# A change to a kernel

A Trainium2 kernel in raw Bass. Each change is traced through the code before it is run; then its result is given, and at the end why.

## The inputs

From the reference program:

~~~python
D_MODEL = 1024
BATCH = 1
SEQ = 512
DEPTH = 2
CHUNK = 64
HEAD_DIM = 64
ROT_DIM = HEAD_DIM // 4
ROPE_THETA = 500000.0
N_HEADS_A = 6
N_HEADS_B = 5
N_HEADS_C = 5
WIDTH_A = N_HEADS_A * HEAD_DIM
WIDTH_B = N_HEADS_B * HEAD_DIM
WIDTH_C = N_HEADS_C * HEAD_DIM
MIX_WIDTH = WIDTH_A + WIDTH_B + WIDTH_C
IDX_HEADS = 8
IDX_DIM = 64
TOPK_MAX = 256
PREV_CHUNKS = 8
BAND = (PREV_CHUNKS + 1) * CHUNK
REL_CLIP = 128
Q_BLOCK = 128
N_BRANCH = 3
FFN_HIDDEN = -(-8 * D_MODEL // (3 * 256)) * 256
RMS_EPS = 1e-6
FORGET_BIAS_LO = 2.0
FORGET_BIAS_HI = 6.0
SPLIT_SIZES = (WIDTH_A, WIDTH_A, WIDTH_A, IDX_HEADS * IDX_DIM, IDX_DIM, IDX_HEADS,
               3 * WIDTH_B, 3 * WIDTH_C, N_HEADS_C, N_BRANCH * D_MODEL)
IN_WIDTH = sum(SPLIT_SIZES)
CTX_LEN = 256
GRID_W = 64
POOL_WIDTH = 512
POOL_WINDOWS = (2, 4, 8, 16)
POOL_GROUPS = len(POOL_WINDOWS)
POOL_GC = POOL_WIDTH // POOL_GROUPS
N_HEADS = 4
V_DIM = 2 * HEAD_DIM
QK_WIDTH = N_HEADS * 2 * HEAD_DIM
ROPE_BASE = 10000.0
def setup_inputs(seed=0):
    out = dict(first_inputs(seed))
    for name, value in second_inputs(seed + 1).items():
        if name != "x":
            out[name + "_2"] = value
    return out
def setup_inputs(seed=0):
    import zlib
    import numpy as np
    out = dict(_drawn_inputs(seed))
    spreads = {}
    factors = {'ada_b': 3.679,
     'norm1_g': 4.099,
     'rel_bias': 3.373,
     'g_mix_2': 7.047,
     'g_mlp_2': 3.836,
     'lam_q2_2': 5.216,
     'g_subln_2': 8.0}
    for name, (base, spread) in spreads.items():
        noise = np.random.default_rng([zlib.crc32(name.encode()), seed]).standard_normal(out[name].shape)
        drawn = base * np.exp(spread * noise) if base else spread * noise
        out[name] = __import__('jax').numpy.asarray(drawn.astype(out[name].dtype))
    for name, factor in factors.items():
        out[name] = (out[name] * factor).astype(out[name].dtype)
    return out
~~~

## The kernel

This version passes the check below. Parts that the changes do not touch are left out, as marked.

~~~python
from contextlib import ExitStack
import numpy as np
import concourse.bass as bass
from concourse import mybir
from concourse.alu_op_type import AluOpType as ALU
F32 = mybir.dt.float32
F32R = mybir.dt.float32r
BF16 = mybir.dt.bfloat16
I32 = mybir.dt.int32
ACT = mybir.ActivationFunctionType
AX = mybir.AxisListType
P = 128
D = 1024
KT = D // P
T = 512
TT = T // P
TC = 256
TA = TC + T
HD = 64
# ... lines 20 to 34 left out
INW = OG + 3 * D
FFN = -(-8 * D // 768) * 256
TILE_OF = {("A", "q"): 0, ("A", "k"): 3, ("A", "v"): 6, ("B", "q"): 14, ("B", "k"): 16, ("B", "v"): 18,
           ("C", "q"): 20, ("C", "k"): 23, ("C", "v"): 26}
TQI, TKI, NT = 9, 13, 29
# ... lines 40 to 45 left out
DFF = 4 * D
# ... lines 47 to 65 left out
    def up(self, *key):
        self.value += self.step
        self.counts[key] = self.value
        return self.sem, self.step
    def note(self, *key):
        self.counts[key] = self.value
    def at(self, *key):
        return self.sem, self.counts.get(key, self.step)
class Map:
    def __init__(self, nc, at):
        self.nc, self.at = nc, at
# ... lines 77 to 91 left out
    for L in range(DEPTH):
# ... lines 93 to 125 left out
def steps2(head, last):
    return sum(STEPS2[kind] + (0 if last or kind not in "qu" else 4) for kind, m in TILES2[head])
def fill_steps(stage):
    return sum(1 if which == "fcol" else KT for _, which, _ in FILL[stage])
def fill_banks(stage):
    n = 0
    for item in FILL[stage]:
        yield *item, FILL_BANKS[stage][n % len(FILL_BANKS[stage])]
# ... lines 134 to 142 left out
def pace(steps, total, slots):
    done = 0
    for i in range(slots):
# ... lines 146 to 151 left out
        yield
def rows_of(w, r0, kt, c0, cols):
    return w[r0:r0 + kt * P].rearrange("(k p) c -> p k c", p=P)[:, :, c0:c0 + cols]
def slab_order(a):
# ... lines 156 to 162 left out
    def matrix(key, w, c0, cols, kt=KT, r0=0):
        order.append((key, kt, cols, [(slice(0, kt), slice(0, cols), P, rows_of(w, r0, kt, c0, cols))]))
    ada("start")
    for l in range(DEPTH):
# ... lines 167 to 200 left out
        for jj in range(KT // 2):
            for br in range(3):
                matrix((l, "gate", jj, br), wi, NT * P + br * D + jj * 256, 256)
            for br in range(3):
                order.append(((l, "branch", jj, br), 3, 256,
                              [(slice(n, n + 1), slice(0, 256), (p0, p0 + rows),
                                a["w_branch"][l][r0:r0 + rows, jj * 256:jj * 256 + 256].rearrange("(k p) c -> p k c", k=1))
                               for n, (r0, (t, p0, rows)) in enumerate(zip(BRANCH_START[3 * br:3 * br + 3], BRANCH[br]))]))
# ... lines 209 to 221 left out
    for L in range(DEPTH):
# ... lines 223 to 237 left out
        for chunk in range(DFF // D):
            for i in range(5):
                if i < 4:
                    matrix((L, "up2", chunk, i), a["w_mlp1_2"][L], chunk * D + i * 256, 256)
# ... lines 242 to 248 left out
            for i in range(4):
                matrix((L, "down2", chunk, i), a["w_mlp2_2"][L], i * 256, 256, r0=chunk * D)
    return order
def program(nc, counts, a):
# ... lines 253 to 262 left out
    ident, perm, meanm, dup, dupperm, sel = (cst[:, n, :] for n in range(6))
    eps = top.take("eps", [P, 1])
# ... lines 265 to 329 left out
    k_t = att2.take("k2", [P, NH2, TA])
# ... lines 331 to 346 left out
    bank = [psum[:, 512 * n:512 * n + 512] for n in range(8)]
# ... lines 348 to 354 left out
    for n, (key, kt, cols, pieces) in enumerate(order):
# ... lines 356 to 365 left out
    meaned, swapped, scored, turned = (signal(n) for n in ("squares_summed", "swapped", "scored", "turned"))
    weighted, aside = signal("values_weighted"), signal("aside_done")
    moved, squared, rooted, h_hi = (signal(n) for n in ("moved_out", "squared", "rooted", "h_rounded"))
    ada_moved, probs, probt_out, biased = (signal(n) for n in ("ada_row_out", "probabilities", "prob_t_out", "bias_made"))
    o_hi, hid_hi, act_misc = signal("o_rounded"), signal("hidden_rounded"), signal("act_aside")
    paired, inverted, scaled, h_lo = (signal(n) for n in ("squares_paired", "inverted", "scaled", "h_split"))
# ... lines 372 to 377 left out
        at = 0 if work.shape[-1] == TA else TC
# ... lines 379 to 397 left out
    def sync_engine():
        for n, (key, kt, cols, pieces) in enumerate(order):
# ... lines 400 to 413 left out
    def gpsimd_engine():
        used = [None, None]
        for n, (key, kt, cols, pieces) in enumerate(order):
# ... lines 417 to 423 left out
            for half, (c0, c1) in enumerate(((0, kt // 2 * cols), (kt // 2 * cols, size))):
# ... lines 425 to 430 left out
    def tensor_engine():
        free = [dve_misc.at("init")] * 8
        tensor.wait_ge(*loaded["const"].at())
        tensor.wait_ge(*loaded["negsel"].at())
        def ada_steps(name, l=None):
# ... lines 436 to 452 left out
            for rnd, slots in enumerate(rounds):
                for c, (layer, j) in enumerate(slots):
# ... lines 455 to 468 left out
                    yield
                free[bk] = ada_moved.at(*slots[-1])
            columns(len(rounds) - 1)
            yield
# ... lines 473 to 476 left out
        def product(out, stationary, moving, first, last, shared=False):
# ... lines 478 to 502 left out
        def wide(keys, w, h, cuts, banks):
# ... lines 504 to 506 left out
            for k in range(KT):
# ... lines 508 to 512 left out
                for n, key in enumerate(keys):
# ... lines 514 to 519 left out
        def sums(segs, work, which, l):
            for s, (x0, x1, h0, m) in enumerate(segs):
# ... lines 522 to 524 left out
                tensor.matmul(bank[bk][:, 0:n], meanm, part_of(work, 0, x0, x1), start=True, stop=False)
            for s, (x0, x1, h0, m) in enumerate(segs):
                bk, n = 7 - s, x1 - x0
                tensor.wait_ge(*squared.at(which, l, s, KT - 1))
                tensor.matmul(bank[bk][:, 0:n], meanm, part_of(work, 1, x0, x1), start=False,
                              stop=True).then_inc(*meaned.up(which, l, s))
# ... lines 531 to 541 left out
        def sum_of(which, l, s, n, bk, work, x0, x1):
            tensor.wait_ge(*free[bk])
            tensor.wait_ge(*paired.at(which, l, s, KT - 2))
            tensor.matmul(bank[bk][:, 0:n], meanm, part_of(work, 0, x0, x1), start=True, stop=False)
            tensor.wait_ge(*squared.at(which, l, s, KT - 1))
            tensor.matmul(bank[bk][:, 0:n], meanm, part_of(work, 1, x0, x1), start=False,
                          stop=True).then_inc(*meaned.up(which, l, s))
# ... lines 549 to 562 left out
        def tile1(l, kind, which, c, bk):
# ... lines 564 to 572 left out
            for k in range(KT):
# ... lines 574 to 586 left out
                yield
# ... lines 588 to 601 left out
        def fill1(l, stage):
            for kind, which, c, bk in fill_banks(stage):
                if which == "fcol":
                    forget_columns(l, bk)
                    yield
                else:
                    yield from tile1(l, kind, which, c, bk)
# ... lines 609 to 659 left out
        def top(l):
            steps = ada_steps("rope", l)
            turns = iter(ROPE_ORDER)
            for n, (kind, which, c, bk) in enumerate(fill_banks("top")):
                for k, _ in enumerate(tile1(l, kind, which, c, bk)):
# ... lines 665 to 740 left out
        def branches(l):
            for jj in range(KT // 2):
# ... lines 743 to 749 left out
                for br in range(3):
# ... lines 751 to 753 left out
                    for q in range(2):
                        bk = 2 + 3 * q + br
                        tensor.wait_ge(*free[bk])
                        for n, (t, p0, rows) in enumerate(BRANCH[br]):
# ... lines 758 to 765 left out
        def residual(key, l, h, segs, ready, i0=0):
            last = len(segs) == 1
            cuts = [(h0, h0 + x1 - x0) for x0, x1, m, h0 in segs]
            for i in range(i0, 4):
# ... lines 770 to 772 left out
                for c in range(2):
# ... lines 774 to 776 left out
                    for s, bk in enumerate(banks):
# ... lines 778 to 803 left out
                attend(l, kind)
            branches(l)
            residual(("out",), l, (yh, yl), [(TC, TA, 0, 0)], {k: [o_lo.at(l, "y", k)] for k in range(KT)})
            norm([(TC, TA, 0, 0)], work_out, "norm2", l)
            feed(l)
        def attend2(L, last, segs, value_tile, swap2):
            units = units2(last)
            per = len(units) // NH2
            ring, held = 0, {}
            def scores(u):
                n, t, nk, _ = units[u]
                if u % per == 0:
                    for part in (1, 2):
                        tensor.wait_ge(*moved.at(L, "in2", part, n))
                        tensor.wait_ge(*roped.at(L, "2", part, n))
                for bk in range(3):
                    tensor.wait_ge(*free[bk])
                if nk > 512:
                    cuts = [(0, 512, nk), (1, 256, nk), (0, 0, 512), (1, 0, 256)]
                else:
                    cuts = [(0, 0, nk), (1, 0, nk)]
                for m, c0, c1 in cuts:
                    if (m, c0, nk) == (1, 0, TA):
                        tensor.wait_ge(*scored.at(L, "2s", u))
                    at = m * max(nk, 512) + c0
                    ins = tensor.matmul(psum[:, at:at + c1 - c0], q_t[HD * m:HD * m + HD, n, t * P:t * P + P],
                                        k_t[HD * m:HD * m + HD, n, c0:c1], start=True, stop=True)
                    if (m, c0) == (0, 512):
                        ins.then_inc(*scored.up(L, "2s", u))
                ins.then_inc(*scored.up(L, "2", u))
                free[0] = free[1] = free[2] = probs.at(L, "2", u)
            def turn(u, j0):
                n, t, nk, _ = units[u]
                q, j1 = u % 2, min(j0 + 4, nk // P)
                if j0 >= j1:
                    return
                tensor.wait_ge(*normed.at(L, "2", u))
                tensor.wait_ge(*free[6])
                for j in range(j0, j1):
                    ins = tensor.transpose(bank[6][:, (j - j0) * P:(j - j0) * P + P], prob2[:, q, j * P:j * P + P], ident)
                ins.then_inc(*turned.up(L, "2", u, j0))
                turned.note(L, "2", u)
                free[6] = probt_out.at(L, "2", u, j0)
            def values(u):
                n, t, nk, is_tok = units[u]
                o = (t - 2) * P if is_tok else t * P
                if u % per == 0 and n % 2 == 0:
                    tensor.wait_ge(*moved.at(L, "v2", n // 2, TA // P - 1))
                tensor.wait_ge(*probt_out.at(L, "2", u))
                if o == 0:
                    tensor.wait_ge(*free[7])
                for j in range(nk // P):
                    ins = tensor.matmul(bank[7][:, o:o + P], v_n[:, j, n * P:n * P + P], probt2[:, j * P:j * P + P],
                                        start=j == 0, stop=j == nk // P - 1)
                ins.then_inc(*weighted.up(L, "2", u))
                if t == TA // P - 1 or (not is_tok and t == 1):
                    free[7] = moved.at(L, "o2", n, is_tok)
# ... lines 861 to 873 stand in the diff
            def pool_out(g):
                nonlocal ring
                tensor.wait_ge(*loaded["pool"].at(L))
                tensor.wait_ge(*dve_misc.at(L, "centred", g))
                for s, (c0, c1) in enumerate(segs):
                    o, bk = PAD if c0 == 0 else 3 * PAD, 3 + ring % 3
                    ring += 1
                    tensor.wait_ge(*free[bk])
                    tensor.matmul(bank[bk][:, 0:c1 - c0], w_pool[:, g, :], u_t[:, g, o + c0:o + c1], start=True,
                                  stop=True).then_inc(*aside.up(L, "pool", g, s))
                    free[bk] = moved.at(L, "pool", g)
            def pool_last(s):
                if s < len(segs):
                    c0, c1 = segs[s]
                    o = PAD if c0 == 0 else 3 * PAD
                    tensor.wait_ge(*dve_misc.at(L, "centred", 0))
                    tensor.wait_ge(*free[6])
                    tensor.matmul(bank[6][:, 0:c1 - c0], w_pool[:, 0, :], u_t[:, 0, o + c0:o + c1], start=True,
                                  stop=True).then_inc(*aside.up(L, "pool", 0, s))
                    free[6] = moved.at(L, "pool", 0, s)
            def out_part(i, k):
                if k == OUT2_ORDER[0]:
                    held["out2", i] = split_slab((L, "out2", i))
                    tensor.wait_ge(*second_half.pop(KT // 2))
                    for n in (2 * i, 2 * i + 1):
                        for c0, c1 in segs:
                            tensor.wait_ge(*free[out2_place(n, c0)[0]])
                hi, lo = held["out2", i]
                tensor.wait_ge(*o_lo.at(L, "2", k))
                for c in range(2):
                    n = 2 * i + c
                    for c0, c1 in reversed(segs):
                        bk, at = out2_place(n, c0)
                        ins = product(bank[bk][:, at:at + c1 - c0], (hi[:, k, c * P:c * P + P], lo[:, k, c * P:c * P + P]),
                                      (gh[:, k, c0:c1], gl[:, k, c0:c1]), k == OUT2_ORDER[0] and not at,
                                      k == OUT2_ORDER[-1] and c0 + at > 0, c0 == 0)
                    if k == OUT2_ORDER[-1]:
                        ins.then_inc(*tile.up(L, "out2", n))
                        for s, (c0, c1) in enumerate(reversed(segs)):
                            free[out2_place(n, c0)[0]] = summed.at(L, "out2", n, s)
                if k == OUT2_ORDER[-1]:
                    tile.note("slab", L, "out2", i)
            def extra(n):
                nonlocal ring
                late = []
                for kind, m in TILES2[n]:
                    if kind == "p":
                        pool_out(m)
                        yield
                    elif kind == "end":
                        for step in range(STEPS2["end"]):
                            if step == 0:
                                pool_out(1)
                            if step in (5, 6):
                                pool_last(6 - step)
                            if step in OUT2_AT:
                                out_part(0, OUT2_AT[step])
                            yield
                    elif kind == "v":
                        w = split_slab((L, "v2", m))
                        for c in range(TA // P):
                            for step in value_tile(m, c, w, 3 + ring % 3):
                                if late:
                                    swap2(*late.pop())
                                yield
                            ring += 1
                        tile.note("slab", L, "v2", m)
                    else:
# ... lines 942 to 946 left out
                        for c0, c1 in (TOK, CTX) if kind == "k" else reversed(segs):
# ... lines 948 to 950 left out
                            for k in range(KT):
# ... lines 952 to 963 left out
                                if c0 or k % 2:
                                    yield
# ... lines 966 to 987 left out
        def second_layer(L):
            last = L == DEPTH - 1
            def value_tile(half, n, w, bk):
                hi, lo = w
                tensor.wait_ge(*free[bk])
                for k in range(KT):
# ... lines 994 to 1000 left out
                    if k % 2:
                        yield
            def swap2(part, n, bk):
                swap((q_t, k_t)[part - 1][:, n, TC:TA], T, bk, (L, "2", part, n), perm2,
# ... lines 1005 to 1029 left out
            for chunk in range(DFF // D):
# ... lines 1031 to 1034 left out
                for i in range(4):
# ... lines 1036 to 1039 left out
                    for c in range(2):
# ... lines 1041 to 1046 left out
                        for s, bk in enumerate(banks):
                            free[bk] = hid_lo.at(L, "2", chunk, n, s)
                    tile.note("slab", L, "up2", chunk, i)
                if chunk in (0, DFF // D - 1):
# ... lines 1051 to 1061 left out
        for L in range(DEPTH):
# ... lines 1063 to 1071 left out
    def scalar_engine():
# ... lines 1073 to 1075 left out
        for m, name in enumerate(("c_cols", "c2_cols", "cctx_cols")):
# ... lines 1077 to 1085 left out
        def ada_steps(name, l=None):
            bk, cols = ADA_BANKS[name]
            for r, slots in enumerate(ada_rounds(ADA[name if l is None else (name, l)])):
                for _ in slots:
                    yield
# ... lines 1091 to 1094 left out
            yield
# ... lines 1096 to 1098 left out
        def square(k, segs, work, which, l, ready):
            for s, (x0, x1, h0, m) in enumerate(segs):
# ... lines 1101 to 1103 left out
                scale = gf1[:, k:k + 1] if (which, l, s) == ("in1", 0, 0) else 1.0
                scalar.activation(part_of(work, 1 + (k + 1) % 2 if k else 0, x0, x1), X[:, k, x0:x1],
                                  ACT.Square, scale=scale).then_inc(*squared.up(which, l, s, k))
        def root(segs, which, l):
            for s, (x0, x1, h0, m) in enumerate(segs):
                mean = bank[7 - s][:, 0:x1 - x0]
                scalar.wait_ge(*meaned.at(which, l, s))
                scalar.activation(mean, mean, ACT.Sqrt, bias=eps[:, 0:1]).then_inc(*rooted.up(which, l, s))
        def enter_root():
            scalar.wait_ge(*meaned.at("final1", None, 0))
            scalar.activation(log1, bank[2][:, :], ACT.Ln, bias=eps[:, 0:1]).then_inc(*act_misc.up("log1"))
            scalar.wait_ge(*act_misc.at("log1"))
            scalar.activation(inverse1, log1, ACT.Exp, scale=-1.0).then_inc(*act_misc.up("inverse1"))
            scalar.wait_ge(*dve_misc.at("mean2"))
            scalar.activation(bank[7][:, :], bank[7][:, :], ACT.Ln, bias=eps[:, 0:1]).then_inc(*act_misc.up("log2"))
            scalar.wait_ge(*dve_misc.at("log12"))
            scalar.activation(bank[7][:, :], bank[7][:, :], ACT.Exp, scale=-0.5).then_inc(*rooted.up("in1", 0, 0))
        def norm(segs, which, l, hi):
# ... lines 1122 to 1128 left out
            for k in range(KT):
                for s, (x0, x1, h0, m) in enumerate(segs):
                    scalar.wait_ge(*scaled.at(which, l, s, k))
                    scalar.activation(hi[:, k, h0:h0 + x1 - x0], bank[4 + n % 2][:, 0:x1 - x0], ACT.Identity,
                                      bias=col[:, 1, k, m:m + 1]).then_inc(*h_hi.up(which, l, s, k))
                    n += 1
        def index(l):
            qi = [val[:].rearrange("p n c -> p (n c)")[:, T * n:T * n + T] for n in range(3)] + [frow[:, 0, :]]
            relu, ki = soft[:, 3:5, :], soft[:, 5, :]
            def move_query(n, bk):
                scalar.wait_ge(*tile.at(l, "qi", n))
                scalar.activation(qi[n], bank[bk][:, :], ACT.Identity,
                                  bias=bt[:, TQI + n:TQI + n + 1]).then_inc(*moved.up(l, "qi", n))
# ... lines 1142 to 1145 left out
            scalar.activation(ki, bank[2][:, :], ACT.Identity, bias=bt[:, TKI:TKI + 1]).then_inc(*moved.up(l, "ki"))
            scalar.activation(z, bank[2][heads_c, :], ACT.Identity, bias=bt[heads_c, TKI:TKI + 1]).then_inc(*moved.up(l, "f"))
# ... lines 1148 to 1164 left out
        def move_tile1(l, kind, which, c, bk):
            key = fill_key(l, kind, which, c)
            scalar.wait_ge(*tile.at(*key))
            if kind == "gate":
                scalar.activation(gate_place(0, c), halved(bk), ACT.Identity,
                                  bias=bg[:, c // 2 * KT + c % 2:c // 2 * KT + c % 2 + 1]).then_inc(*moved.up(*key))
            elif which == "q":
                scalar.activation(queries(kind, c), bank[bk][:, :], ACT.Identity, bias=bq[:, KINDS.index(kind), c:c + 1],
                                  scale=HD ** -0.5).then_inc(*moved.up(*key))
            elif which == "k":
                t0 = TILE_OF[kind, "k"] + c
                scalar.activation(keys(kind, c), bank[bk][:, :], ACT.Identity,
                                  bias=bt[:, t0:t0 + 1]).then_inc(*moved.up(*key))
            else:
# ... lines 1179 to 1185 left out
                scalar.activation(staged(kind, c), bank[bk][:, :], ACT.Identity,
                                  bias=bt[:, t0:t0 + 1]).then_inc(*moved.up(*key))
# ... lines 1188 to 1192 left out
        def forget_log(l):
            scalar.wait_ge(*dve_misc.at(l, "absf"))
            scalar.activation(F, F, ACT.Exp, scale=-1.0).then_inc(*act_misc.up(l, "expf"))
            scalar.wait_ge(*act_misc.at(l, "expf"))
            scalar.activation(F, F, ACT.Ln, bias=1.0).then_inc(*act_misc.up(l, "lnf"))
        def fill1(l, stage):
            for kind, which, c, bk in fill_banks(stage):
                for k in range(1 if which == "fcol" else KT):
# ... lines 1201 to 1206 left out
                    yield
# ... lines 1208 to 1216 left out
        def attend(l, kind):
            heads = HEADS[kind]
            units = [(h, i) for h in HEAD_ORDER[kind] for i in range(TT)]
            def bias(u):
# ... lines 1221 to 1229 left out
                scalar.activation(biast[:, q, 0:w], bank[6 + u // TT % 2][:, 0:w], ACT.Identity,
                                  bias=fcol[:, i, h:h + 1]).then_inc(*biased.up(l, u))
            def exponential(u):
                w, q, bk = (units[u][1] + 1) * P, u % 2, u % 2
                nm, rs = stat[:, u % 4, 0:1], stat[:, u % 4, 1:2]
                src, scale = bank[bk][:, 0:w], 1.0 if kind == "A" else -1.0
# ... lines 1236 to 1238 left out
                scalar.activation(prob[:, q, 0:w], src, ACT.Exp, bias=nm, scale=scale,
# ... lines 1240 to 1273 left out
            if kind == "C":
                bias(0)
            for u in range(len(units) + 2):
                if u + 1 < len(units):
                    if kind == "B" and units[u + 1][1] == 1 and units[u + 1][0] + 1 < heads:
                        diagonals(l, units[u + 1][0] + 1)
                    if kind == "C":
                        bias(u + 1)
# ... lines 1282 to 1298 left out
        def branches(l):
            scalar.wait_ge(*weighted.at(l, "C", HC * TT - 1))
            for jj in range(KT // 2):
                for br in range(3):
                    for q in range(2):
# ... lines 1304 to 1310 left out
                        scalar.activation(g, halved(q), ACT.Sigmoid,
                                          bias=bg[:, br * KT + jj * 2 + q:br * KT + jj * 2 + q + 1]).then_inc(
# ... lines 1313 to 1317 left out
        def feed(l):
            trickle = ada_steps("feed", l) if l == DEPTH - 1 else iter(())
            for t0, nt in CHUNKS1:
                for t in range(t0, t0 + nt):
# ... lines 1322 to 1329 left out
                    scalar.activation(sg[:, q, :], bank[2 * q][:, :], ACT.Sigmoid).then_inc(*act_misc.up(l, "sig", t))
# ... lines 1331 to 1339 left out
        def first_layer(l):
# ... lines 1341 to 1358 left out
            if l == DEPTH - 1:
                scalar.wait_ge(*meaned.at("ctx1", 0, 0))
                scalar.activation(bank[6][:, 0:TC], bank[6][:, 0:TC], ACT.Sqrt,
                                  bias=eps[:, 0:1]).then_inc(*rooted.up("in1", 0, 1))
# ... lines 1363 to 1370 left out
        def lambdas(L):
            scalar.wait_ge(*dve_misc.at(L, "lam"))
            scalar.activation(lams[:, 2:4], lams[:, 0:2], ACT.Exp).then_inc(*act_misc.up(L, "lam"))
        def second_layer(L):
# ... lines 1375 to 1379 left out
            if L == 0:
                scalar.wait_ge(*scaled.at("in1", 0, 0, KT - 1))
                scalar.activation(bank[7][:, :], log1, ACT.Exp, scale=-0.5).then_inc(*act_misc.up("rstd1"))
# ... lines 1383 to 1386 left out
            def move_tile(part, n, places):
                scalar.wait_ge(*tile.at(L, "in2", part, n))
                for (c0, c1), (bk, at) in zip([CTX, TOK] if part == 2 else segs, places):
# ... lines 1390 to 1393 left out
                    else:
                        ins = scalar.activation((q_t, k_t)[part - 1][:, n, c0:c1], src, ACT.Copy,
                                                scale=HD ** -0.5 if part == 1 else 1.0)
                ins.then_inc(*moved.up(L, "in2", part, n))
                moved.note(L, "in2", part, n, "tok")
            def move_segment(part, n, c0, c1, bk):
# ... lines 1400 to 1404 left out
                else:
                    ins = scalar.activation((q_t, k_t)[part - 1][:, n, c0:c1], src, ACT.Copy,
                                            scale=HD ** -0.5 if part == 1 else 1.0)
# ... lines 1408 to 1427 left out
            for chunk in range(DFF // D):
# ... lines 1429 to 1432 left out
                for n in range(KT):
                    if chunk or n >= 2:
                        next(trickle, None)
                    for s, (c0, c1) in enumerate(segs):
                        bk = n % 4 if last else 2 * (n % 3) + s
                        scalar.wait_ge(*tile.at(L, "up2", chunk, n))
                        if count >= 2:
                            scalar.wait_ge(*dve_misc.at(L, "square", count - 2))
                        scalar.activation(sq2[:, count % 2, 0:c1 - c0], bank[bk][:, 0:c1 - c0],
                                          ACT.Relu).then_inc(*moved.up(L, "relu2", chunk, n, s))
                        count += 1
                    for s, (c0, c1) in enumerate(segs):
                        bk = n % 4 if last else 2 * (n % 3) + s
                        scalar.wait_ge(*dve_misc.at(L, "square", count - len(segs) + s))
                        if chunk and not n and not s:
                            scalar.wait_ge(*tile.at(L, "down2", chunk - 1, KT - 1))
                        scalar.copy(uh2[:, n, c0:c1], bank[bk][:, 0:c1 - c0]).then_inc(*hid_hi.up(L, "2", chunk, n, s))
                if chunk in (0, DFF // D - 1):
                    finish(trickle)
            for n in range(KT):
                key = ("final", None) if last else ("in1", L + 1)
                square(n, outs, work2, *key,
                       [summed.at(L, "down2", DFF // D - 1, n, s) for s in range(len(outs))])
        def attend2(L, last, segs, move_segment, move_values):
            units = units2(last)
            per = len(units) // NH2
            ring = 0
            def exponential(u):
                n, t, nk, _ = units[u]
                nm, rs = stat2[:, u % 4, 0:2], stat2[:, u % 4, 2:4]
                scalar.wait_ge(*maxed.at(L, "2", u))
                if u >= 2:
                    scalar.wait_ge(*turned.at(L, "2", u - 2))
                scalar.activation(prob2[:, u % 2, 0:nk], psum[:, 0:nk], ACT.Exp, bias=nm[:, 0:1], accum_out=rs[:, 0:1])
                if u:
                    scalar.wait_ge(*normed.at(L, "2", u - 1))
                at = max(nk, 512)
                scalar.activation(second2[:, 0:nk], psum[:, at:at + nk], ACT.Exp, bias=nm[:, 1:2],
                                  accum_out=rs[:, 1:2]).then_inc(*probs.up(L, "2", u))
            def take_out(u, j0):
                n, t, nk, _ = units[u]
                j1 = min(j0 + 4, nk // P)
                if j0 >= j1:
                    return
                scalar.wait_ge(*turned.at(L, "2", u, j0))
                if j0 == 0 and u:
                    scalar.wait_ge(*weighted.at(L, "2", u - 1))
                scalar.copy(probt2[:, j0 * P:j1 * P], bank[6][:, 0:(j1 - j0) * P]).then_inc(*probt_out.up(L, "2", u, j0))
                probt_out.note(L, "2", u)
            def out(u):
                n, t, nk, is_tok = units[u]
                if t == TA // P - 1 or (not is_tok and t == 1):
                    c0, c1 = TOK if is_tok else CTX
                    scalar.wait_ge(*weighted.at(L, "2", u))
                    scalar.copy(q_t[:, n, c0:c1], bank[7][:, 0:c1 - c0]).then_inc(*moved.up(L, "o2", n, is_tok))
                    if is_tok:
                        x0 = TC if last else 0
                        scalar.wait_ge(*moved.at(L, "o2", n, 1))
# ... lines 1491 to 1501 stand in the diff
            def pool_out(g):
                nonlocal ring
                for s, (c0, c1) in enumerate(segs):
                    o, bk = PAD if c0 == 0 else 3 * PAD, 3 + ring % 3
                    ring += 1
                    scalar.wait_ge(*aside.at(L, "pool", g, s))
                    ins = scalar.activation(u_t[:, g, o + c0:o + c1], bank[bk][:, 0:c1 - c0], ACT.Copy,
                                            scale=pcol2[:, 2 * KT + g:2 * KT + g + 1])
                ins.then_inc(*moved.up(L, "pool", g))
            def pool_last(s):
                if s < len(segs):
                    c0, c1 = segs[s]
                    o = PAD if c0 == 0 else 3 * PAD
                    scalar.wait_ge(*aside.at(L, "pool", 0, s))
                    scalar.activation(u_t[:, 0, o + c0:o + c1], bank[6][:, 0:c1 - c0], ACT.Copy,
                                      scale=pcol2[:, 2 * KT:2 * KT + 1]).then_inc(*moved.up(L, "pool", 0, s))
                moved.note(L, "pool", 0)
            def high(k):
                x0 = TC if last else 0
                if k < NH2:
                    scalar.wait_ge(*moved.at(L, "pool", k))
                    if not last:
                        scalar.copy(gh[:, k, 0:TC], u_t[:, k, PAD:PAD + TC])
                    ins = scalar.copy(gh[:, k, TC:TA], u_t[:, k, 3 * PAD + TC:3 * PAD + TA])
                else:
                    scalar.wait_ge(*scaled.at(L, "head", k - NH2))
                    ins = scalar.copy(gh[:, k, x0:TA], q_t[:, k - NH2, x0:TA])
                ins.then_inc(*o_hi.up(L, "2", k))
            def extra(n):
                nonlocal ring
                for kind, m in TILES2[n]:
                    if kind == "p":
                        pool_out(m)
                        yield
                    elif kind == "end":
                        scalar.wait_ge(*tile.at(L, "in2", 0, 0))
                        for step in range(STEPS2["end"]):
                            if step == 1:
                                pool_out(1)
                            if step in (5, 6):
                                pool_last(6 - step)
                            if step in SPLIT2_AT:
                                high(SPLIT2_AT[step])
                            yield
                    elif kind == "v":
                        for step in range(STEPS2["v"]):
                            if step % 4 == 3:
                                move_values(m, step // 4, 3 + ring % 3)
                                ring += 1
                            yield
                    else:
                        for c0, c1 in (TOK, CTX) if kind == "k" else reversed(segs):
                            for k in range(KT):
                                if k == KT - 1:
                                    move_segment(PART2[kind], m, c0, c1, 3 + ring % 3)
                                    ring += 1
                                if c0 or k % 2:
                                    yield
# ... lines 1560 to 1578 left out
        scalar.activation(cond_sigmoid[:], cond_in[:], ACT.Sigmoid).then_inc(*act_misc.up("cond"))
        scalar.wait_ge(*dve_misc.at("angles"))
        scalar.activation(ropec[:], ropec[:], ACT.Sin)
        scalar.activation(ropes[:], ropes[:], ACT.Sin).then_inc(*act_misc.up("sines"))
# ... lines 1583 to 1592 left out
        for L in range(DEPTH):
            second_layer(L)
        root([(TC, TA, TC, 1)], "final", None)
    def vector_engine():
# ... lines 1597 to 1600 left out
        vector.memset(eps[:], EPS)
# ... lines 1602 to 1604 left out
        vector.wait_ge(*act_misc.at("cond"))
# ... lines 1606 to 1609 left out
        def ada_finish(name, l=None):
# ... lines 1611 to 1613 left out
            for r, slots in enumerate(rounds):
# ... lines 1615 to 1632 left out
        def add_square(k, segs, work, which, l):
            for s, (x0, x1, h0, m) in enumerate(segs):
                total = part_of(work, 0, x0, x1)
                if 1 <= k < KT - 1:
                    vector.wait_ge(*squared.at(which, l, s, k))
# ... lines 1638 to 1641 left out
        def invert(segs, which, l):
            for s, (x0, x1, h0, m) in enumerate(segs):
                rstd = bank[7 - s][:, 0:x1 - x0]
                vector.wait_ge(*rooted.at(which, l, s))
                vector.reciprocal(rstd, rstd).then_inc(*inverted.up(which, l, s))
                vector.wait_ge(*inverted.at(which, l, s))
        def enter():
            vector.wait_ge(*meaned.at("in1", 0, 0))
            vector.wait_ge(*act_misc.at("inverse1"))
            vector.tensor_tensor(bank[7][:, :], bank[7][:, :], inverse1, ALU.mult).then_inc(*dve_misc.up("mean2"))
            vector.wait_ge(*act_misc.at("log2"))
            vector.tensor_tensor(bank[7][:, :], bank[7][:, :], log1, ALU.add).then_inc(*dve_misc.up("log12"))
            vector.wait_ge(*rooted.at("in1", 0, 0))
        def leave():
            vector.wait_ge(*act_misc.at("rstd1"))
# ... lines 1657 to 1660 left out
        def norm(segs, which, l, hi, lo):
# ... lines 1662 to 1669 left out
            def scale(n):
# ... lines 1671 to 1685 left out
            for n in range(len(steps) + 1):
                if n < len(steps):
                    scale(n)
# ... lines 1689 to 1692 left out
        def angles():
# ... lines 1694 to 1706 left out
            parts.append(float(np.float32(np.round((tau - parts[0]) * 2 ** 21) / 2 ** 21)))
            parts.append(float(tau - parts[0] - parts[1]))
            for quarter, red in ((0.25, ropec), (0.0, ropes)):
                chain(vector.tensor_scalar(turns[:], angle[:], float(1.0 / tau), quarter, ALU.mult, ALU.add))
# ... lines 1711 to 1717 left out
                if quarter:
                    chain(vector.tensor_scalar(red[:], red[:], float(np.pi / 2), None, ALU.add))
# ... lines 1720 to 1730 left out
        def rope2(L, part, n, bk):
            x, y, key = (q_t, k_t)[part - 1][:, n, TC:TA], bank[bk][:, :], (L, "2", part, n)
# ... lines 1733 to 1739 left out
        def index(l):
# ... lines 1741 to 1753 left out
            for n, (p0, p1) in enumerate(((0, HD), (HD, P))):
                vector.tensor_tensor(ki_alone[p0:p1, n, :], bank[6][p0:p1, :], ki[p0:p1, :],
                                     ALU.add).then_inc(*roped.up(l, "ki"))
            vector.tensor_scalar(wicol[:], bank[4][:, :].rearrange("p (n c) -> p n c", n=TT)[:, :, WICOL:WICOL + HI],
                                 float(HI ** -0.5 * HD ** -0.5), None, ALU.mult).then_inc(*dve_misc.up(l, "wi"))
# ... lines 1759 to 1806 left out
        def forget(l, part, bk):
# ... lines 1808 to 1811 left out
            elif part == "sum":
                vector.wait_ge(*act_misc.at(l, "lnf"))
# ... lines 1814 to 1822 left out
        def fill1(l, stage):
            column_bank = None
            for kind, which, c, bk in fill_banks(stage):
                if which == "fcol":
                    column_bank = bk
                for k in range(1 if which == "fcol" else KT):
                    if k == 4 and kind == "C" and (which, c) in FORGET_AT:
                        forget(l, FORGET_AT[which, c], column_bank)
                    yield
        def attend(l, kind):
            heads = HEADS[kind]
            units = [(h, i) for h in HEAD_ORDER[kind] for i in range(TT)]
            def prepare(h):
                bias = biast[:, h % 2, :]
                vector.wait_ge(*loaded["diagonals"].at(l, h))
                vector.tensor_copy(bias[:, 256:512], relt[:, 256:0:-1])
                vector.tensor_copy(bias[:, 0:256],
                                   relt[:, 383:384].to_broadcast((P, 256))).then_inc(*dve_misc.up(l, "diagonals", h))
                vector.wait_ge(*dve_misc.at(l, "diagonals", h))
                vector.memset(bias[0:CHUNK, 448:512], NEG).then_inc(*dve_misc.up(l, "band", h))
                vector.wait_ge(*dve_misc.at(l, "band", h))
            def maximum(u):
# ... lines 1845 to 1850 left out
                else:
# ... lines 1852 to 1856 left out
                    ins = vector.tensor_tensor_reduce(out=bank[bk][:, 0:w], in0=bank[bk][:, 0:w], in1=extra, scale=-1.0,
                                                      scalar=3e38, op0=ALU.add, op1=ALU.min, accum_out=nm)
                ins.then_inc(*maxed.up(l, kind, u))
            def normalise(u):
# ... lines 1861 to 1863 left out
                vector.reciprocal(rr, rs).then_inc(*inverted.up(l, kind, u))
                vector.wait_ge(*inverted.at(l, kind, u))
# ... lines 1866 to 1909 left out
        def residual(key, l, part, segs, then=()):
            last = len(segs) == 1
            for n in range(KT):
                vector.wait_ge(*tile.at(l, *key, n | 1 if key == ("out2",) and n < 4 else n))
                for s, (x0, x1, m, _) in enumerate(segs):
# ... lines 1915 to 1927 left out
        def feed(l):
            for t0, nt in CHUNKS1:
                for t in range(t0, t0 + nt):
                    q = t % 2
                    vector.wait_ge(*act_misc.at(l, "sig", t))
# ... lines 1933 to 1948 left out
                if t0 == CHUNKS1[-1][0]:
# ... lines 1950 to 1953 left out
                    else:
                        then = [(seg, work1, "final1", None), (seg, work2, "in1", 0)]
                        vector.wait_ge(*rooted.at("in1", 0, 1))
                        vector.reciprocal(bank[6][:, 0:TC], bank[6][:, 0:TC]).then_inc(*inverted.up("in1", 0, 1))
                        vector.wait_ge(*inverted.at("in1", 0, 1))
# ... lines 1959 to 1962 left out
        def query_bias(l):
            vector.wait_ge(*loaded["cols"].at(l))
            for n, tile0 in enumerate(TILE_OF[kind, "q"] for kind in KINDS):
# ... lines 1966 to 1994 left out
        def lambdas(L):
            lam0 = 0.8 - 0.6 * float(np.exp(-0.3 * L))
# ... lines 1997 to 2002 left out
            vector.wait_ge(*act_misc.at(L, "lam"))
# ... lines 2004 to 2017 left out
        def second_layer(L):
# ... lines 2019 to 2040 left out
            for chunk in range(DFF // D):
                for n in range(KT):
                    for s, (c0, c1) in enumerate(segs):
# ... lines 2044 to 2048 left out
                    for s, (c0, c1) in enumerate(segs):
# ... lines 2050 to 2059 left out
                if chunk == DFF // D - 1:
# ... lines 2061 to 2065 left out
        def centred_mean(L, g, segs):
            s_a, s_b = window[:, 0, :], window[:, 1, :]
            win, u = WINDOWS[g], u_t[:, g, :]
            vector.wait_ge(*moved.at(L, "in2", 0, g))
            vector.wait_ge(*dve_misc.at(L, "zero"))
            if g < 3:
                vector.wait_ge(*dve_misc.at(L, "centred", g + 1))
            vector.tensor_tensor(s_a[:, 1:UPAD], u[:, 0:UPAD - 1], u[:, 1:UPAD],
                                 ALU.add).then_inc(*dve_misc.up(L, "window", g, 1))
            yield
            cur, nxt = s_a, s_b
            step, lo, hi_ = 1, 1, UPAD
            while 2 * step < win:
                vector.wait_ge(*dve_misc.at(L, "window", g, step))
                lo, hi_ = lo + step, hi_ - step
                vector.tensor_tensor(nxt[:, lo:hi_], cur[:, lo - step:hi_ - step], cur[:, lo + step:hi_ + step],
                                     ALU.add).then_inc(*dve_misc.up(L, "window", g, 2 * step))
                yield
                cur, nxt = nxt, cur
                step *= 2
            vector.wait_ge(*dve_misc.at(L, "window", g, step))
            for c0, c1 in segs:
                o = PAD if c0 == 0 else 3 * PAD
                x0, x1 = o + c0, o + c1
                vector.tensor_tensor(cur[:, x0:x0 + 8], cur[:, x0:x0 + 8], edge[:, g, 0:8], ALU.mult)
                vector.tensor_tensor(cur[:, x1 - 8:x1], cur[:, x1 - 8:x1], edge[:, g, 8:16],
                                     ALU.mult).then_inc(*dve_misc.up(L, "edges", g, c0))
                yield
            for c0, c1 in segs:
                o = PAD if c0 == 0 else 3 * PAD
                x0, x1 = o + c0, o + c1
                vector.wait_ge(*dve_misc.at(L, "edges", g, c0))
                vector.scalar_tensor_tensor(out=u[:, x0:x1], in0=cur[:, x0:x1], scalar=1.0 / win, in1=u[:, x0:x1],
                                            op0=ALU.mult, op1=ALU.subtract).then_inc(*dve_misc.up(L, "centred", g))
                yield
        def attend2(L, last, segs):
            units = units2(last)
            per = len(units) // NH2
            x0 = TC if last else 0
            ring = 0
            def maximum(u):
                n, t, nk, _ = units[u]
                vector.wait_ge(*scored.at(L, "2", u))
                vector.tensor_reduce(
                    stat2[:, u % 4, 0:2],
                    psum[:, 0:2 * max(nk, 512)].rearrange("p (m k) -> p m k", m=2)[:, :, 0:nk],
                    AX.X, ALU.max, negate=True).then_inc(*maxed.up(L, "2", u))
            def combine(u):
                n, t, nk, _ = units[u]
                rs, rr = stat2[:, u % 4, 2:4], stat2[:, u % 4, 4:6]
                e0, e1 = prob2[:, u % 2, 0:nk], second2[:, 0:nk]
                vector.wait_ge(*probs.at(L, "2", u))
                vector.reciprocal(rr, rs).then_inc(*inverted.up(L, "2", u))
                vector.wait_ge(*inverted.at(L, "2", u))
                vector.tensor_scalar(e1, e1, rr[:, 1:2], lams[:, 5:6], ALU.mult,
                                     ALU.mult).then_inc(*dve_misc.up(L, "second_map", u))
                vector.wait_ge(*dve_misc.at(L, "second_map", u))
                vector.scalar_tensor_tensor(out=e0, in0=e0, scalar=rr[:, 0:1], in1=e1, op0=ALU.mult,
# ... lines 2124 to 2131 stand in the diff
            def low(k):
                vector.wait_ge(*o_hi.at(L, "2", k))
                if k < NH2:
                    if not last:
                        vector.tensor_tensor(gl[:, k, 0:TC], u_t[:, k, PAD:PAD + TC], gh[:, k, 0:TC].bitcast(F32), ALU.subtract)
                    ins = vector.tensor_tensor(gl[:, k, TC:TA], u_t[:, k, 3 * PAD + TC:3 * PAD + TA],
                                               gh[:, k, TC:TA].bitcast(F32), ALU.subtract)
                else:
                    vector.wait_ge(*scaled.at(L, "head", k - NH2))
                    ins = vector.tensor_tensor(gl[:, k, x0:TA], q_t[:, k - NH2, x0:TA], gh[:, k, x0:TA].bitcast(F32),
                                               ALU.subtract)
                ins.then_inc(*o_lo.up(L, "2", k))
            def extra(n):
                nonlocal ring
                late, chain = [], iter(())
                for kind, m in TILES2[n]:
                    if (kind, m) in CENTRE_IN:
                        chain = centred_mean(L, CENTRE_IN[kind, m], segs)
                    if kind == "p":
                        for _ in chain:
                            pass
                        ring += len(segs)
                        yield
                    elif kind == "end":
                        for _ in chain:
                            pass
                        chain = centred_mean(L, 0, segs)
                        for step in range(STEPS2["end"]):
                            if step in SPLIT2_AT:
                                low(SPLIT2_AT[step])
                            for _ in range(2):
                                next(chain, None)
                            yield
                    elif kind == "v":
                        for step in range(STEPS2["v"]):
                            if late:
                                rope2(L, *late.pop())
                            next(chain, None)
                            if step % 4 == 3:
                                ring += 1
                            yield
                    else:
                        for c0, c1 in (TOK, CTX) if kind == "k" else reversed(segs):
                            for k in range(KT):
                                if k == 1 and late:
                                    rope2(L, *late.pop())
                                if c0 or k % 2:
                                    next(chain, None)
                                    yield
                            if c0 and PART2[kind]:
                                rotate = (PART2[kind], m, 3 + ring % 3)
                            ring += 1
                        if PART2[kind]:
                            late.append(rotate)
            ended = []
            for s in range(len(units) + 1):
                if s % per == 0 and s < len(units):
                    n = s // per
# ... lines 2190 to 2204 left out
        vector.wait_ge(*act_misc.at("sines"))
# ... lines 2206 to 2217 left out
        for L in range(DEPTH):
# ... lines 2219 to 2237 left out
def constants():
# ... lines 2239 to 2245 left out
    consts = np.stack([ident, swap, np.full((P, P), 1.0 / D, np.float32), dup, dup @ swap, sel], 1)
# ... lines 2247 to 2260 left out
    for g, w in enumerate(WINDOWS):
# ... lines 2262 to 2268 left out
def packed_columns():
    def head(o, h):
        return list(range(o + h * HD, o + h * HD + HD))
    def heads(o, hs):
        return [c for h in hs for c in head(o, h)]
    zero = [-1]
    cols = list(range(3 * WA)) + heads(OQI, range(HI))
    cols += head(OKI, 0) + list(range(OF, OF + HC)) + zero * (WICOL - FCOL - HC) + list(range(OWI, OWI + HI))
# ... lines 2277 to 2279 left out
    for o in (0, WC, 2 * WC):
        cols += heads(OC + o, range(4)) + head(OB + o, 4) + head(OC + o, 4)
    return np.array(cols + list(range(OG, INW)))
# ... lines 2283 to 2307 left out
def kernel(**inputs):
# ... lines 2309 to 2311 left out
    def build(counts):
# ... lines 2313 to 2315 left out
        a["out"] = nc.dram_tensor("out_t", (D, T), F32, kind="ExternalOutput").ap()
# ... lines 2317 to 2324 left out
~~~

## The check

Each version is built for the chip and then run in the instruction-level simulator with its race detector on. The run must end, and the outputs must be finite and agree with the reference within bounds. A version can fail by a data race, a semaphore race, a deadlock, NaN or inf, wrong values, a read of memory that it has not written, or a refusal by the build. The simulator fills memory that was never written with NaN and refuses most reads of bytes that still belong to an earlier tile.

## Change 1, to the kernel above

~~~diff
--- before.py
+++ after.py
@@ -861,13 +861,14 @@
                     if is_tok:
                         ended.append(head_norm(n))
             def head_norm(n):
-                for s, (c0, c1) in reversed(list(enumerate(segs))):
-                    tensor.wait_ge(*squared.at(L, "head", n))
-                    tensor.wait_ge(*free[6])
-                    tensor.matmul(bank[6][:, 0:c1 - c0], meanm, k_t[:, n, c0:c1], start=True,
-                                  stop=True).then_inc(*meaned.up(L, "head", n, s))
-                    free[6] = rooted.at(L, "head", n, s)
-                    yield
+                tensor.wait_ge(*squared.at(L, "head", n))
+                for s, (c0, c1) in enumerate(segs):
+                    bk = 6 if c0 else 7
+                    tensor.wait_ge(*free[bk])
+                    ins = tensor.matmul(bank[bk][:, 0:c1 - c0], meanm, k_t[:, n, c0:c1], start=True, stop=True)
+                    free[bk] = rooted.at(L, "head", n, c0)
+                ins.then_inc(*meaned.up(L, "head", n))
+                yield
             def head_step():
                 if ended and next(ended[0], "done") == "done":
                     ended.pop(0)
@@ -1491,11 +1492,15 @@
                         scalar.activation(k_t[:, n, x0:TA], q_t[:, n, x0:TA], ACT.Square).then_inc(*squared.up(L, "head", n))
                         ended.append(head_norm(n))
             def head_norm(n):
-                for s, (c0, c1) in reversed(list(enumerate(segs))):
-                    scalar.wait_ge(*meaned.at(L, "head", n, s))
-                    scalar.activation(k_t[:, n, c0:c1], bank[6][:, 0:c1 - c0], ACT.Sqrt, bias=eps[:, 0:1],
-                                      scale=float(D // P)).then_inc(*rooted.up(L, "head", n, s))
-                    yield
+                x0 = TC if last else 0
+                scalar.wait_ge(*meaned.at(L, "head", n))
+                for c0, c1 in segs:
+                    scalar.activation(k_t[:, n, c0:c1], bank[6 if c0 else 7][:, 0:c1 - c0], ACT.Ln, bias=eps[:, 0:1],
+                                      scale=float(D // P)).then_inc(*rooted.up(L, "head", n, c0))
+                scalar.wait_ge(*rooted.at(L, "head", n, TC))
+                scalar.activation(k_t[:, n, x0:TA], k_t[:, n, x0:TA], ACT.Exp,
+                                  scale=-0.5).then_inc(*inverted.up(L, "head", n))
+                yield
             def head_step():
                 if ended and next(ended[0], "done") == "done":
                     ended.pop(0)
@@ -2124,8 +2129,6 @@
                                             op1=ALU.add).then_inc(*normed.up(L, "2", u))
             def head_norm(n):
                 ho, rms = q_t[:, n, x0:TA], k_t[:, n, x0:TA]
-                vector.wait_ge(*rooted.at(L, "head", n, 0))
-                vector.reciprocal(rms, rms).then_inc(*inverted.up(L, "head", n))
                 vector.wait_ge(*inverted.at(L, "head", n))
                 vector.scalar_tensor_tensor(out=ho, in0=ho, scalar=lams[:, 6:7], in1=rms, op0=ALU.mult,
                                             op1=ALU.mult).then_inc(*scaled.up(L, "head", n))
~~~

### Trace

1. The diff by hunk.
   - Tensor `head_norm`: one `squared` wait, then both segments. The token segment goes to bank 6 and the context segment (`c0 == 0`) to bank 7. `meaned` is raised once under `(L, "head", n)`, `free[bk]` becomes `rooted.at(L, "head", n, c0)`, and there is one `yield` in place of one per segment.
   - Scalar `head_norm`: one `meaned` wait, `Ln` from bank 6 or 7 into `k_t[:, n, c0:c1]` raising `rooted` under `c0`, a wait on `rooted` for `TC`, then `Exp` in place with scale -0.5, raising `inverted` under `(L, "head", n)`.
   - Vector `head_norm`: the `rooted` wait and the `reciprocal` with its `inverted` increment go. The wait on `inverted.at(L, "head", n)` stays.

2. Arithmetic. The old path took sqrt(8·mean + eps), since `D // P` = 8, then a reciprocal. The new path takes exp(-0.5·ln(8·mean + eps)), which is the same number. `Ln` and `Exp` with a `[P, 1]` bias and a constant scale already appear in `enter_root`. ScalarE may read PSUM and write SBUF. The values are legal and finite.

3. Can `Ln` overwrite `k_t` while the matmul still reads it? Scalar waits for `meaned.at(L, "head", n)`, which is raised by `ins`, the last matmul of the loop. With two segments the first matmul carries no increment. The Trainium skill's TensorE page states that matmuls start and complete in program order, so one increment on the last covers both. `Exp` reads what both `Ln`s wrote. It waits for the `TC` increment, which is the later one if `segs` lists context first. That list is not printed, but in-order ScalarE increments make the last count cover an earlier one. This closes.

4. Keys. The tensor names `rooted.at(L, "head", n, c0)` with `c0` in {0, `TC`}, and scalar raises exactly those. With `last`, `x0` is `TC`; a token-only list gives only `TC` and bank 6. `meaned` is raised and awaited under the three-part key. No key is left unmatched.

5. Bank 7. `values(u)` writes `bank[7][:, o:o + P]` and waits for `free[7]` only where `o == 0`. After the last token unit of head n, `free[7]` is `moved.at(L, "o2", n, is_tok)`. If `head_step` runs before `values` of the next head's first unit, `free[7]` becomes `rooted` and that unit waits for it. If it runs after, the context matmul with `start=True` lands on columns 0 to 255 over a value already there, because `free[7]` still names the old move. The calls of `head_step` are among the left-out lines, so this place stays open.

6. `inverted`. Who raises it? The printed class has
   `self.value += self.step`, `self.counts[key] = self.value`, `return self.sem, self.step`,
   so each signal is one semaphore with one running total, and `at` gives that same semaphore with the recorded total. The total follows the order in which the Python code calls `up`, with no engine in it. Such totals are correct if run-time increments arrive in that order, which one engine's queue provides for its compute instructions.

7. Before the change the printed increments of `inverted` are all on vector: `invert`, `normalise`, `combine`, the `("in1", 0, 1)` reciprocal and `head_norm`. The new line `scale=-0.5).then_inc(*inverted.up(L, "head", n))` is on scalar. One running total now spans two independent instruction streams, each written by its own function: `scalar_engine` and then `vector_engine` in the text.

8. Numbers, taking scalar written first and a step of 1. `DEPTH` is 2 and there are 4 heads, so the scalar function records `inverted` totals 1 to 8 for `(0, "head", 0)` to `(1, "head", 3)`. The vector function then begins at 9. Its first raise, for example in `invert`, is
   `vector.reciprocal(rstd, rstd).then_inc(*inverted.up(which, l, s))`
   followed by `vector.wait_ge(*inverted.at(which, l, s))`.
   The reciprocal takes the semaphore from 0 to 1, and the wait asks for at least 9.

9. Can the missing 8 arrive from scalar? They come from `head_norm` in `second_layer`, which scalar reaches only after its first-layer work. That work waits on vector: `norm` waits for `scaled.at(which, l, s, k)`, which vector raises after the inverse, and attention needs vector's maxima. Vector stands at its first `inverted` wait, so scalar never reaches the first head. Nothing else raises the semaphore, so all engines stop.

10. Does the other order help? Suppose vector were written first, with N increments of its own. Then `(0, "head", 0)` gets N + 1. When vector reaches that wait in the middle of second layer 0, it has made far fewer than N increments: `combine` of later heads, all of layer 1 and the later norms lie behind it in its own queue. Scalar can add at most its head increments. Vector also stops here. In this order a scalar increment could also satisfy an earlier vector `combine` wait one count early, which would be a semaphore race shortly before the stop.

11. Does a second build with recorded `counts` change this? `counts.get(key, self.step)` supplies totals for forward references. It reproduces the same totals and does not split the semaphore by engine.

12. The removed vector `rooted` wait: would vector still see finished `k_t`? The intended order is `Exp` raising `inverted` before the multiply, so the data dependency is named correctly. The fault is the counter it is placed on, not a missing link.

13. Weighing. The bank 7 question depends on unprinted call order and lies in the second layers. The mixed `inverted` count stops vector at its first inversion, on every schedule, when the engines are written in textual order; in the other order it stops at the first head. A semaphore race is the nearest alternative, but with scalar first no scalar increment ever runs for a wait to be confused by. The forecast is a hang.

Verdict before the run: it deadlocks (chance of passing: 5 in 100).

### Result

The version deadlocked.

~~~text
DeadlockException: Deadlock detected!
simulate(): machine quiescent with 48 timeline(s) still parked — deadlock:
  core 0 I-145: parked on SemWait { wait: SyncWait { sync_type: semaphore, id: 121, ant_name: Some("weights_split"), wait_mode: sem_ge_imm, wait_value: Some(6), wait_reg: None }, receive_overhead_ns: 0 }
  core 0 I-21388: parked on SemWait { wait: SyncWait { sync_type: semaphore, id: 144, ant_name: Some("scaled"), wait_mode: sem_ge_imm, wait_value: Some(1), wait_reg: None }, receive_overhead_ns: 8 }
  core 0 I-24846: parked on SemWait { wait: SyncWait { sync_type: semaphore, id: 143, ant_name: Some("inverted"), wait_mode: sem_ge_imm, wait_value: Some(9), wait_reg: None }, receive_overhead_ns: 11 }
[cut]
~~~

## Trying a fix

Steps 6 to 9 found it: I-24846 waits for `inverted` at 9, step 8's number, and I-21388 for `scaled` at 1, step 9's return link. The message is cut. A repair needs a ScalarE-only count; `rooted` already is one. No other printed place slips.

~~~diff
--- before.py
+++ after.py
@@ -1500,5 +1500,5 @@
                 scalar.wait_ge(*rooted.at(L, "head", n, TC))
                 scalar.activation(k_t[:, n, x0:TA], k_t[:, n, x0:TA], ACT.Exp,
-                                  scale=-0.5).then_inc(*inverted.up(L, "head", n))
+                                  scale=-0.5).then_inc(*rooted.up(L, "head", n))
                 yield
             def head_step():
@@ -2130,5 +2130,5 @@
             def head_norm(n):
                 ho, rms = q_t[:, n, x0:TA], k_t[:, n, x0:TA]
-                vector.wait_ge(*inverted.at(L, "head", n))
+                vector.wait_ge(*rooted.at(L, "head", n))
                 vector.scalar_tensor_tensor(out=ho, in0=ho, scalar=lams[:, 6:7], in1=rms, op0=ALU.mult,
                                             op1=ALU.mult).then_inc(*scaled.up(L, "head", n))
~~~

`inverted` is again raised by VectorE alone, and the three-part `rooted` key is new, raised after both `Ln` increments in one queue, so VectorE's first inversion can pass. The open risk is bank 7 from step 5: a `head_step` after the next head's first `values` would overwrite live columns, or the engines could wait on each other there. The order of the `head_step` calls likely avoids both. Chance of passing: 66 in 100.

The patched version passed the check.

The run confirms that VectorE's wait can be met once the increment counts on `rooted`; it was not run on a chip. The patch cures the fault and gives up nothing: `Ln`, `Exp`, the single step and both banks stay. That `rooted` and `inverted` each have one raiser is read from printed lines; the try assumed it of the left-out ones. The order of `head_step`, guessed as "likely", is not shown by the pass.

## Why change 1 failed

The rule comes from the code: `up` numbers a signal by one running total, in the order in which the engine functions are written, so the totals can be trusted where compute instructions of one engine's queue raise them all. Before the change the `reciprocal` in VectorE's `head_norm` raised `inverted`, in the same queue as the signal's other printed increments. A chip would hang too: the code's wait values cannot be met by any timing.

The trace in hindsight. The forecast before the run, a hang, was right. Steps 6 to 9 decided it, and they hold. Step 8's order, scalar function before vector, rested on the order of the text; the count in the message confirms it, so step 10's other order does not arise. Step 5's doubt over bank 7 rested on the left-out `head_step` calls. The patched version keeps that bank 7 code and passed, so no fault showed there in the simulator; this does not settle it for a chip.

To carry over. When an increment moves to another engine in code that numbers a semaphore by one running total, check that all increments of that signal still come from compute instructions of one queue, or that waits order them across the queues as they are numbered, and recount the first wait value of the engine that kept the rest.
